# A change to a kernel

A Trainium2 kernel in raw Bass. Each change is traced through the code before it is run; then its result is given, and at the end why.

## The inputs

From the reference program:

~~~python
D_MODEL = 1024
BATCH = 1
SEQ = 256
DEPTH = 2
HEAD_DIM = 64
N_HEADS = 4
BRANCH_WIDTH = N_HEADS * HEAD_DIM
N_BRANCHES = 4
Q_BLOCK = 128
RMS_EPS = 1e-6
DSW_PATTERNS = ((128, 1), (512, 4), (2048, 16))
MLA_Q_RANK = 192
MLA_KV_RANK = 128
MLA_NOPE_DIM = 64
MLA_ROPE_DIM = 32
MLA_V_DIM = 64
ROPE_THETA = 10000.0
NSA_CMP_BLOCK = 32
NSA_CMP_STRIDE = 16
NSA_CMP_HIDDEN = 128
NSA_SEL_BLOCK = 64
NSA_TOP_N = 16
NSA_WINDOW = 512
NSA_KV_DIM = 64
NSA_FORCE_SCORE = 1e9
N_ALIBI_HEADS = 8
D_IN = sum(w for _, w in IN_SPLITS)
N_MIXERS = 2
N_ATTN_LAYERS = (DEPTH + 1) // 2
N_RWKV_LAYERS = DEPTH // 2
DA_HEADS = 8
DA_HEAD_DIM = D_MODEL // (2 * DA_HEADS)
DA_QBLOCK = 128
RMS_EPS_2 = 1e-5
RW_HEAD = 64
RW_HEADS = D_MODEL // RW_HEAD
RW_DECAY_LORA = max(32, int(round(1.8 * D_MODEL ** 0.5 / 32)) * 32)
RW_AAA_LORA = max(32, int(round(1.8 * D_MODEL ** 0.5 / 32)) * 32)
RW_MV_LORA = max(32, int(round(1.3 * D_MODEL ** 0.5 / 32)) * 32)
RW_GN_EPS = 64e-5
MOE_GROUPS = 4
def setup_inputs(seed=0):
    out = dict(first_inputs(seed))
    for name, value in second_inputs(seed + 1).items():
        if name != "x":
            out[name + "_2"] = value
    return out
def setup_inputs(seed=0):
    import zlib
    import numpy as np
    out = dict(_drawn_inputs(seed))
    spreads = {}
    factors = {'mla_q_norm': 7.563,
     'mla_kv_norm': 4.418,
     'nsa_b1': 8.0,
     'nsa_b2': 6.786,
     'b_merge': 8.0,
     'attn_subln_g_2': 6.259,
     'rw_w1_2': 8.0,
     'rw_w2_2': 8.0,
     'rw_a0_2': 5.66,
     'rw_k_k_2': 8.0,
     'rw_k_a_2': 7.034,
     'rw_lnx_g_2': 22.492,
     'rw_lnx_b_2': 24.318,
     'moe_rg_b_2': 8.0,
     'moe_re_b_2': 8.0}
    for name, (base, spread) in spreads.items():
        noise = np.random.default_rng([zlib.crc32(name.encode()), seed]).standard_normal(out[name].shape)
        drawn = base * np.exp(spread * noise) if base else spread * noise
        out[name] = __import__('jax').numpy.asarray(drawn.astype(out[name].dtype))
    for name, factor in factors.items():
        out[name] = (out[name] * factor).astype(out[name].dtype)
    return out
~~~

## The kernel

This version passes the check below. Parts that the changes do not touch are left out, as marked.

~~~python
import math
from contextlib import ExitStack
import numpy as np
import concourse.bass as bass
from concourse import mybir
F = mybir.dt.float32
ALU = mybir.AluOpType
ACT = mybir.ActivationFunctionType
AX = mybir.AxisListType.X
ADD, SUB, MUL, MAX, MIN = ALU.add, ALU.subtract, ALU.mult, ALU.max, ALU.min
P = 128
S = 256
D = 1024
NT = 2
KT = 8
# ... lines 16 to 18 left out
CAP = 32
# ... lines 20 to 24 left out
def tables():
# ... lines 26 to 29 left out
    cnt = np.zeros((S, S))
# ... lines 31 to 36 left out
        for tt in range(NT):
# ... lines 38 to 40 left out
    per_tile("bc", np.stack([np.where(dist >= 0, -sl_c[h] * dist, NEG) for h in HORD]))
# ... lines 42 to 47 left out
    for tt in range(NT):
# ... lines 49 to 58 left out
    out["idn"] = np.eye(P)
    i = np.arange(P)
    out["upp"] = (i[:, None] > i[None, :]).astype(float)
    out["one"] = np.ones((P, P))
    out["hnd32"] = (i[:, None] // 64 == np.arange(32)[None, :]).astype(float)
    out["dnh"] = (i[:, None] % 32 == i[None, :] // 64).astype(float)
    out["hnd"] = (i[:, None] // 64 == np.arange(2)[None, :]).astype(float)
    a, b = i[:, None] % 64, np.arange(64)[None, :]
    out["mlt"] = (a < b).astype(float)
    out["mle"] = (a <= b).astype(float)
    out["m16"] = ((a < b) & (a // 16 == b // 16)).astype(float)
    out["n16"] = ((a > b) & (a // 16 == b // 16)).astype(float)
    out["m32"] = ((a < b) & (a // 16 != b // 16) & (a // 32 == b // 32)).astype(float)
    out["n32"] = ((a > b) & (a // 16 != b // 16) & (a // 32 == b // 32)).astype(float)
    out["m64"] = ((a < b) & (a // 32 != b // 32)).astype(float)
    out["n64"] = ((a > b) & (a // 32 != b // 32)).astype(float)
# ... lines 75 to 81 stand in the diff
FIRST_TABLES = ("ba0", "ba1", "bc0", "bc1", "cm0", "cm1", "st0", "cos", "sin", "upp")
class Done:
    def __init__(self, sem):
        self.sem, self.n, self.at, self.known = sem, 0, {}, False
    def one(self, name=None):
        self.n += 1
# ... lines 88 to 90 left out
    def to(self, count, name=None):
        by, self.n = count - self.n, count
        assert by > 0
        if name is not None:
            self.name(name)
        return self.sem, by
    def name(self, name):
        assert not self.known or self.at[name] == self.n, (name, self.at[name], self.n)
        self.at[name] = self.n
    def __call__(self, name):
        return self.sem, self.at[name] if self.known else 1
    def all(self):
# ... lines 103 to 115 left out
class Slots:
# ... lines 117 to 130 left out
    def last(self, name):
        self.of[name] = len(self.tiles) - 1
        return self.tiles[-1]
    def __call__(self, name):
        return self.tiles[self.of.get(name, 0)]
class Chunks:
    def __init__(self, sems):
        self.sems, self.at = sems, {}
    def landed(self, name):
        k, _, count = self.at.get(name, (0, None, 16))
        return self.sems[k], count
# ... lines 142 to 145 left out
def bc(ap, shape):
    return ap.to_broadcast(shape)
# ... lines 148 to 159 left out
def memory(nc, T, out, ctx):
    m = Memory()
    tabs = tables()
    def sb(name, w, parts=P):
        return ctx.enter_context(nc.sbuf_tensor(name, [parts, w], F))[:, :]
# ... lines 165 to 167 left out
    m.dve, m.act, m.pool, m.pe = Done(sem("dve_done")), Done(sem("act_done")), Done(sem("pool_done")), Done(sem("pe_done"))
    m.engines = (m.dve, m.act, m.pool, m.pe)
    m.ps = Slots([ctx.enter_context(nc.psum_tensor(f"ps{i}", [P, 1024], F))[:, :] for i in range(4)])
    m.ring = [sb(f"ring{i}", SLOT) for i in range(RING)]
    m.w = Chunks([sem(f"ring_landed{i}") for i in range(RING + MORE)])
    m.x_landed, m.consts_landed, m.first_landed = sem("x_landed"), sem("consts_landed"), sem("first_landed")
    m.rows_landed, m.stored = sem("rows_landed"), sem("stored")
    m.n_rows = 0
    m.x = sb("x", 2 * D).rearrange("p (t d) -> p t d", t=NT)
    m.hb = sb("hb", 2 * D).rearrange("p (t d) -> p t d", t=NT)
# ... lines 178 to 189 stand in the diff
    m.tcom = sb("tcom", sum(tabs[k].shape[1] for k in common))
    o = 0
    for k in common:
        tab[k] = m.tcom[:, o:o + tabs[k].shape[1]]
        o += tabs[k].shape[1]
    for t in range(NT):
        tab[f"cz{t}"] = sb(f"cz{t}", tabs[f"cz{t}"].shape[1])
    m.idn = tab["idn"]
    m.vec = sb("vec", T["vecs"].shape[1])
    m.row = sb("row", T["rows"].shape[1])
    m.rw36 = sb("rw36", 2 * KT * 36).rearrange("p (l k n) -> p l k n", l=2, k=KT)
    m.lnr = sb("lnr", 2 * D).rearrange("p (a d) -> p a d", a=2)
# ... lines 202 to 216 left out
        tab[k] = carve(tabs[k].shape[1])
# ... lines 218 to 235 left out
    at[0] = z0
    f.cq = carve(704).rearrange("p (t n) -> p t n", t=NT)
    f.cT = carve(768).rearrange("p (k s) -> p k s", k=3)
    at[0] = z0
    f.blk, f.kcv = carve(960).rearrange("p (q a n) -> p q a n", q=32, a=2), carve(256)
    at[0] = b0
# ... lines 242 to 244 left out
    at[0] = b0
# ... lines 246 to 248 left out
    at[0] = b0 + 512
    f.ob = carve(512).rearrange("p (t n) -> p t n", t=NT)
    f.sp, f.lg = [m.Sb[1], m.Sb[0]], [m.Pb[1], m.Pb[0]]
    at[0] = 0
# ... lines 253 to 259 left out
    at[0] = 0
    e = m.moe = Memory()
    e.acc = m.mT.rearrange("p k s -> p (k s)").rearrange("p (t d) -> p t d", t=NT)
    e.gates, e.sel, e.pos = (carve(64).rearrange("p (t n) -> p t n", t=NT) for _ in range(3))
    e.flag, e.flag2 = (carve(16).bitcast(mybir.dt.int32) for _ in range(2))
    e.pad = carve(1)
    e.xe = [carve(1024) for _ in range(2)]
    e.ogT = [carve(512) for _ in range(2)]
    e.oh = carve(256)
    scratch = at[0]
# ... lines 270 to 280 stand in the diff
    e.lo = carve(72).rearrange("p (t n) -> p t n", t=NT)
    e.ex, e.eq, e.k1, e.k2 = (carve(64).rearrange("p (t n) -> p t n", t=NT) for _ in range(4))
    e.mx, e.gp, e.ix, e.m1, e.m2 = (carve(2) for _ in range(5))
    e.g_oh = carve(8).rearrange("p (t n) -> p t n", t=NT)
    e.em, e.e2 = (carve(64).rearrange("p (t n) -> p t n", t=NT) for _ in range(2))
    at[0] = 0
# ... lines 287 to 289 left out
    r.rT, r.kT, r.kk, r.aT, r.Lc = (big() for _ in range(5))
# ... lines 291 to 294 left out
    mark = at[0]
    r.xx, r.xa, r.lw = (big() for _ in range(3))
    r.xb, r.xc = m.mT, m.hb.rearrange("p t d -> p (t d)").rearrange("p (k s) -> p k s", k=KT)
    r.loT, r.om = carve(256), carve(8)
    r.bT, r.aa = r.aT, r.kk
    at[0] = mark
    r.own = [carve(1024) for _ in range(6)]
    r.mu, r.va = ([carve(16) for _ in range(2)] for _ in range(2))
    r.S = [None, r.st.rearrange("p k n -> p (k n)"), tab["cz1"][:, 0:512], tab["cz1"][:, 512:1024]]
    return m
def tensor_program(t, m):
    pe, act, dve, pool = m.pe, m.act, m.dve, m.pool
    tab, idn, hT, x = m.tab, m.idn, m.hT, m.x
    ps = m.ps
    ps.restart()
    def mm(lst, name=None):
        for n, (o, l, r, first, last) in enumerate(lst):
            i = t.matmul(o, l, r, start=first, stop=last, skip_group_check=True)
            if n == len(lst) - 1:
                i.then_inc(*pe.one(name))
    def mm_to(lst, count, name):
        for n, (o, l, r, first, last) in enumerate(lst):
            i = t.matmul(o, l, r, start=first, stop=last, skip_group_check=True)
            if n == len(lst) - 1:
                i.then_inc(*pe.to(count, name))
    def tr(lst, name=None):
        for n, (o, a, e) in enumerate(lst):
            i = t.transpose(o, a, e)
            if n == len(lst) - 1:
                i.then_inc(*pe.one(name))
    def tile(name, *free):
        p, old = ps.take(name, *free)
        for engine, done in old:
            t.wait_ge(*engine(done))
        return p
# ... lines 330 to 336 left out
    def attn(T, score, vals, *ready):
# ... lines 338 to 350 left out
        def values():
            for i in (1, 0):
                p = tile(f"{T} pv{i}", (dve, f"{T} o{i}"))
                t.wait_ge(*act(f"{T} pt{i}"))
# ... lines 355 to 362 left out
    def first_layer(l):
        f, L = m.first, f"l{l} "
        qT, kT, v, gates = f.qT, f.kT, f.v, []
# ... lines 366 to 368 left out
        def tok_major(name, wn, w, kw, c0, *free):
            p = tile(L + name, *free)
            o = p.rearrange("p (t n) -> p t n", t=NT)
            t.wait_ge(*m.w.landed(L + wn))
            mm(proj_tok(hT, wcols(m.w(L + wn), KT, kw), KT, [o[:, i, 0:w] for i in range(NT)], slice(c0, c0 + w)), L + name)
        def heads_T(name, wn, kw, c0, n, *free):
            p = tile(L + name, *free)
            t.wait_ge(*m.w.landed(L + wn))
            mm(proj_T(wcols(m.w(L + wn), KT, kw), hT, KT,
                      [(p[:, i * 256:(i + 1) * 256], slice(c0 + i * P, c0 + (i + 1) * P)) for i in range(2 * n)]), L + name)
        def fill(n=2):
            for _ in range(n):
# ... lines 381 to 385 left out
                t.wait_ge(*m.w.landed(wn))
# ... lines 387 to 399 left out
        def merge(b):
            wn = L + f"branch{b}"
            w = wcols(m.w(wn), 2, D)
            for half in range(2):
                name = L + f"merge{b}{half}"
                p = tile(name, (dve, name + " out"))
                t.wait_ge(*m.w.landed(wn))
# ... lines 407 to 414 left out
        lst = proj_tok(hT, wcols(m.w(L + "in1"), KT, 512), KT, [o[:, i, :] for i in range(NT)], slice(0, 512))
        t.wait_ge(*m.w.landed(L + "in1"))
# ... lines 417 to 443 left out
        lst = []
# ... lines 445 to 455 left out
        lst = []
# ... lines 457 to 480 left out
        t.wait_ge(*m.w.landed(L + "in4"))
        lst = [(p[:, 0:256], wv[:, k, 0:128], hT[:, k, :], k == 0, k == 7) for k in range(KT)]
# ... lines 483 to 490 left out
        lst = []
# ... lines 492 to 504 left out
        t.wait_ge(*m.w.landed(L + "nsa1"))
# ... lines 506 to 518 left out
        lst = [(p[64 * hh:64 * hh + 64, 0:32], m.w2n[l][:, 0, :], f.hid[:, 0, :], True, True) for hh in range(2)]
# ... lines 520 to 536 left out
        for i in (1, 0):
            p = tile(L + f"n pv{i}", (dve, L + f"n o{i}"))
            t.wait_ge(*act(L + f"n pt{i}"))
# ... lines 540 to 557 left out
        sp, lst = f.sp, []
# ... lines 559 to 569 left out
        lst = []
# ... lines 571 to 583 left out
        for i in range(NT):
            p = tile(L + f"out{i}", (dve, L + f"x{i}"))
            ws = [wcols(m.w(L + f"wout{half}"), KT, 512) for half in range(2)]
            for half in range(2):
                t.wait_ge(*m.w.landed(L + f"wout{half}"))
# ... lines 589 to 597 left out
    def product(n, srcT, i, part, ks):
        name = f"{n} out{i}"
        if ks[0] == 0:
            tile(name, (dve, f"{n} ln{i}"))
            ps.held.add(ps.of[name])
            for half in range(2):
                t.wait_ge(*m.w.landed(f"{n} wo{half}"))
# ... lines 605 to 621 left out
    def diff_attention():
        d = m.diff
        units = [(g, i) for g in range(4) for i in (1, 0)]
        def opened(n, part, *free):
            if part == 0:
                tile(n, *free)
                ps.held.add(ps.of[n])
                t.wait_ge(*m.w.landed(n))
# ... lines 630 to 651 left out
        def back(g, i):
            n = f"da{g}{i} "
            a = (d.Sb, d.S2)[g % 2][i][:, 0:2 * P * (i + 1)]
            p = tile(n + "tr", (act, n + "pt"))
# ... lines 656 to 658 left out
            t.wait_ge(*act(n + "pt"))
# ... lines 660 to 710 left out
    def moe(l):
        e, M = m.moe, f"moe{l} "
# ... lines 713 to 721 left out
        psum = ps.tiles
        pg, pt = psum[2], psum[3]
# ... lines 724 to 735 left out
        for half in range(2):
            gather(psum[0][:, 512 * half:512 * half + 512], half, M + f"first gather{half}")
        t.wait_ge(*dve(M + "0 places"))
        gates_T(psum[1][:, 0:512], M + "first gatesT")
        for pr in range(E // 2):
            N, N0, N1 = M + f"{pr} ", M + f"{pr - 1} ", M + f"{pr + 1} "
            wg, wd = [N + f"gu{q}" for q in range(4)], [N + f"dn{q}" for q in range(2)]
            gv, dv = ([wcols(m.w(w), 2, 2 * D) for w in ws] for ws in (wg, wd))
            before = m.pe.n
# ... lines 745 to 747 left out
            with t.If(many != 0):
                most = t.value_load(e.flag2[0:1, pr:pr + 1], min_val=0, max_val=1)
                with t.If(most != 0):
                    t.wait_ge(*dve(N + "all in"))
                    t.wait_ge(*act(N + "all in"))
                    for w in wg:
                        t.wait_ge(*m.w.landed(w))
                    for a in range(2):
                        bufs = (psum[0], psum[1]) if a else (pg, pt)
                        lst = [(dst[:, n * 256:(n + 1) * 256], gv[k // 2][:, k % 2, a * D + c * 512 + n * P:a * D + c * 512 + (n + 1) * P],
# ... lines 758 to 764 stand in the diff
                    next_four(pr, pg, N + "f ")
                    for w in wd:
                        t.wait_ge(*m.w.landed(w))
                    t.wait_ge(*dve(N + "f hid1"))
                    for a in range(2):
                        h3 = e.hid[a].rearrange("p (k s) -> p k s", k=4)
                        if a:
                            t.wait_ge(*act(N1 + "all in"))
                            t.wait_ge(*dve(N + "f xe"))
                        for i in range(NT):
                            buf = (pg, pt)[i] if a else psum[i]
                            lst = [(buf[:, n * 512:(n + 1) * 512], h3[:, k, i * P:(i + 1) * P],
# ... lines 777 to 823 stand in the diff
                if pr:
                    t.wait_ge(*act(N0 + "s gu"))
                else:
                    t.wait_ge(*act(N + "all in"))
                if pr == 0:
                    t.wait_ge(*dve(M + "first xe"))
                elif pr % 2 == 0:
                    t.wait_ge(*dve(N0 + "s xe"))
                for q in range(4):
# ... lines 833 to 839 stand in the diff
                next_four(pr, pt, N + "s ")
                t.wait_ge(*dve(N + "s hs"))
                for q in range(2):
# ... lines 843 to 856 stand in the diff
        ps.free = [((dve, M + "experts"), (act, M + "experts"))] * 4
        pe.name(M + "end")
        t.wait_ge(*dve(M + "end"))
        t.wait_ge(*act(M + "end"))
    def rwkv():
        r = m.rw
        B = blocks(m)
        for half, n in enumerate(("rw in0", "rw in1")):
            p = tile(n, (dve if half else act, n + " out"))
            tr([(p[:, (k % 4) * 256 + i * P:(k % 4) * 256 + i * P + P], x[:, i, k * P:(k + 1) * P], idn)
                for k in range(4 * half, 4 * half + 4) for i in range(NT)], n)
        def proj(name, ready, src):
            for half in range(2):
                n = f"rw {name}{half}"
                p = tile(n, (act, n))
                t.wait_ge(*m.w.landed(n))
# ... lines 873 to 879 left out
        t.wait_ge(*m.w.landed("rw lora1"))
# ... lines 881 to 884 left out
        for base, n_ in ((0, "lw"), (64, "aT")):
            for half in range(2):
# ... lines 887 to 889 left out
                t.wait_ge(*m.w.landed("rw lora2"))
# ... lines 891 to 900 left out
        lst = [(p[:, 0:256], lv[:, k, 128:256], r.xb[:, k, :], k == 0, k == 7) for k in range(KT)]
# ... lines 902 to 909 left out
        sg = r.xx[:, 2:4, :]
# ... lines 911 to 919 left out
        def values(half):
# ... lines 921 to 923 left out
            t.wait_ge(*m.w.landed(n))
# ... lines 925 to 945 left out
        def tokens(i, n, src):
# ... lines 947 to 950 left out
        t.wait_ge(*dve("rw kk out"))
# ... lines 952 to 955 left out
        for i in range(NT):
            t.wait_ge(*dve(f"rw{i} D out"))
# ... lines 958 to 1088 left out
def vector_program(v, m):
    pe, act, dve, pool = m.pe, m.act, m.dve, m.pool
    tab, x, ps, sml, vcol, rrow = m.tab, m.x, m.ps, m.sml, m.vcol, m.rrow
    def after_own():
        if dve.n:
            v.wait_ge(*dve.all())
    def tt(o, a, b, op, name=None):
        after_own()
        v.tensor_tensor(o, a, b, op).then_inc(*dve.one(name))
    def ts(o, a, s1, s2, op0, op1, name=None):
        after_own()
        if op1 is None:
            v.tensor_scalar(o, a, s1, None, op0).then_inc(*dve.one(name))
        else:
            v.tensor_scalar(o, a, s1, s2, op0, op1).then_inc(*dve.one(name))
    def stt(o, a, s, b, op0, op1, name=None):
        after_own()
        v.scalar_tensor_tensor(out=o, in0=a, scalar=s, in1=b, op0=op0, op1=op1).then_inc(*dve.one(name))
    def red(o, a, op, name=None):
        after_own()
        v.tensor_reduce(o, a, AX, op).then_inc(*dve.one(name))
    def rec(o, a, name=None):
        after_own()
        v.reciprocal(o, a).then_inc(*dve.one(name))
    def cp(o, a, name=None):
        after_own()
        v.tensor_copy(o, a).then_inc(*dve.one(name))
    def ms(o, val, name=None):
        after_own()
        v.memset(o, val).then_inc(*dve.one(name))
# ... lines 1119 to 1166 left out
    def first_layer(l):
# ... lines 1168 to 1172 left out
        def merge(b):
            for half in range(2):
                n = L + f"merge{b}{half}"
                sg = f.sgates[b][:, 1024 * half:1024 * half + 1024]
# ... lines 1177 to 1223 left out
        x1, x2 = qk[:, :, 0:16], qk[:, :, 16:32]
# ... lines 1225 to 1382 left out
    def diff_attention():
# ... lines 1384 to 1395 left out
        def front(g, i):
            n = f"da{g}{i}"
            if g > 1:
                v.wait_ge(*pe(f"da{g - 2}{i} tr"))
# ... lines 1400 to 1448 left out
    def route(l, i):
        e, M = m.moe, f"moe{l} "
        lo, eq, em, e2 = e.lo[:, i], e.eq[:, i], e.em[:, i], e.e2[:, i]
# ... lines 1452 to 1472 left out
        e, M = m.moe, f"moe{l} "
        tt(e.ex[:, :, 0:4], e.lo[:, :, 0:4], bc(e.mx.unsqueeze(2), [P, 2, 4]), SUB)
        tt(e.m2, e.m2, e.m1, SUB, M + "gates in")
    def gates_of(l):
        e, M = m.moe, f"moe{l} "
# ... lines 1478 to 1480 left out
        v.wait_ge(*act(M + "gates exp"))
# ... lines 1482 to 1490 left out
    def moe(l):
        e, M = m.moe, f"moe{l} "
        acc, pos, gates, psum = e.acc, e.pos, e.gates, ps.tiles
        ts(pos, e.sel, -1000.0, 1000.0, MUL, ADD)
        gate_in(l)
        pg, pt = psum[2], psum[3]
        oh4 = e.oh.rearrange("p (t e n) -> p t e n", t=NT, e=4)
        io = tab["ios"][:, 0:CAP]
        def places(four, name=None):
            if four < E // 4:
# ... lines 1501 to 1505 left out
                for q in range(2):
                    og5 = e.og[q].rearrange("p (t h e n) -> p t h e n", t=NT, h=2, e=2)
                    e2 = slice(4 * four + 2 * q, 4 * four + 2 * q + 2)
                    for h in range(2):
                        tt(og5[:, :, h], oh4[:, :, 2 * q:2 * q + 2, :], bc(gates[:, :, e2].unsqueeze(3), [P, 2, 2, CAP]), MUL,
                           name if q and h else None)
        def next_four(pr, buf, way):
            if pr // 2 + 1 < E // 4:
                v.wait_ge(*pe(way + "gather"))
                cp(e.xe[(pr // 2 + 1) % 2][:, 512 * (pr % 2):512 * (pr % 2) + 512], buf[:, 0:512])
                if pr % 2:
                    v.wait_ge(*pe(way + "gatesT"))
                    places(pr // 2 + 2)
            dve.name(way + "xe")
        p = ps(M + "count")
# ... lines 1521 to 1527 stand in the diff
            gates_of(l)
        v.wait_ge(*pe(M + "count"))
        tt(pos, pos, p[:, 0:64].rearrange("p (t n) -> p t n", t=NT), ADD)
        places(0, M + "0 places")
        v.wait_ge(*pool(M + "acc zero"))
        v.wait_ge(*pe(M + "first gather1"))
        cp(e.xe[0][:, 512:1024], psum[0][:, 512:1024], M + "first xe")
        v.wait_ge(*pe(M + "first gatesT"))
        places(1)
        dve.name(M + "0 all in")
        for pr in range(E // 2):
            N, N1 = M + f"{pr} ", M + f"{pr + 1} "
            before = dve.n
# ... lines 1541 to 1543 left out
            with v.If(many != 0):
                most = v.value_load(e.flag2[0:1, pr:pr + 1], min_val=0, max_val=1)
                with v.If(most != 0):
                    for a in range(2):
                        bufs = (psum[0], psum[1]) if a else (pg, pt)
                        v.wait_ge(*act(N + f"f sig{a}"))
                        tt(e.hid[a], e.hid[a], bufs[0], MUL)
                        tt(e.hid[a], e.hid[a], bufs[1], MUL, N + f"f hid{a}")
                    next_four(pr, pg, N + "f ")
                    for a in range(2):
                        for i in range(NT):
                            buf = (pg, pt)[i] if a else psum[i]
                            g = gates[:, i, 2 * pr + a:2 * pr + a + 1]
                            if a and i:
# ... lines 1558 to 1587 stand in the diff
                v.wait_ge(*act(N + "s sig"))
                tt(e.sg, e.sg, g5[:, :, :, 0], MUL)
                tt(e.hs, e.sg, g5[:, :, :, 1], MUL, N + "s hs")
                next_four(pr, pt, N + "s ")
                v.wait_ge(*pe(N + "s back0"))
# ... lines 1593 to 1599 stand in the diff
        v.wait_ge(*pe(M + "end"))
        v.wait_ge(*act(M + "end"))
    def rwkv():
        r = m.rw
        hT, xx, kT, kk, aT, Lc, lw, rT = m.hT, r.xx, r.kT, r.kk, r.aT, r.Lc, r.lw, r.rT
        B = blocks(m)
# ... lines 1606 to 1608 left out
        ts(xx[:, :, 0:1], hT[:, :, 0:1], -1.0, None, MUL, None)
        tt(xx[:, :, 1:S], hT[:, :, 0:S - 1], hT[:, :, 1:S], SUB)
        def mix(i, dst):
            for k in range(KT):
                stt(dst[:, k, :], xx[:, k, :], vcol("mu", 8 * i + k), hT[:, k, :], MUL, ADD, f"rw mix{i}" if k == KT - 1 else None)
# ... lines 1614 to 1620 left out
        v.wait_ge(*act("rw kk"))
# ... lines 1622 to 1631 left out
        for k in range(KT):
            after_own()
            v.tensor_tensor_scan(Lc[:, k, :], tab["rst"], lw[:, k, :], 0.0, MUL, ADD).then_inc(*dve.one())
# ... lines 1635 to 1641 left out
        for n0 in range(0, 4, 2):
            v.wait_ge(*pe(f"rw kk{n0}"))
# ... lines 1644 to 1655 left out
        v.wait_ge(*act("rw e2"))
# ... lines 1657 to 1756 left out
def scalar_program(s, m):
    pe, act, dve = m.pe, m.act, m.dve
    T, tab, x, ps, sml, vcol = m.T, m.tab, m.x, m.ps, m.sml, m.vcol
    def after_own():
        if act.n:
            s.wait_ge(*act.all())
    def fn(o, a, f, name=None, bias=None, scale=1.0, acc=None):
        after_own()
        k = {"scale": scale}
        if bias is not None:
            k["bias"] = bias
        if acc is not None:
            k["accum_out"] = acc
        s.activation(o, a, f, **k).then_inc(*act.one(name))
    def cp(o, a, name=None):
        after_own()
        s.activation(o, a, ACT.Copy).then_inc(*act.one(name))
# ... lines 1774 to 1795 left out
    def first_layer(l):
        f, L, gates = m.first, f"l{l} ", []
# ... lines 1798 to 1817 left out
        def powers(T, was):
            for i in (1, 0):
                if was:
                    s.wait_ge(*pe(f"{was} tr{i}"))
                exps(str(i), T, m.Sb[i], m.Pb[i], P * (i + 1))
        def turned(T):
            for i in (1, 0):
                s.wait_ge(*pe(f"{T} tr{i}"))
# ... lines 1826 to 1873 left out
        for i in (1, 0):
            s.wait_ge(*pe(L + f"s tr{i}"))
            exps(str(i), L + "n", m.Sb[i], m.Pb[i], 32)
        heads_out("d q", ((f.qT, "d qT"),))
        for i in (1, 0):
            s.wait_ge(*pe(L + f"n tr{i}"))
# ... lines 1880 to 1924 left out
    def diff_attention():
# ... lines 1926 to 1943 left out
        def back(g, i):
            n = f"da{g}{i} "
            s.wait_ge(*pe(n + "tr"))
            cp(d.PTb[i][:, 0:2 * P * (i + 1)], ps(n + "tr")[:, 0:2 * P * (i + 1)], n + "pt")
# ... lines 1948 to 1990 left out
    def moe(l):
        e, M = m.moe, f"moe{l} "
        psum = ps.tiles
        g4 = e.ex[:, :, 0:4]
        s.wait_ge(*dve(M + "gates in"))
        fn(g4, g4, ACT.Exp)
        fn(e.m2, e.m2, ACT.Exp, M + "gates exp")
        pg, pt = psum[2], psum[3]
# ... lines 1999 to 2002 left out
        def last(o, a, count, name):
            after_own()
            s.activation(o, a, ACT.Copy).then_inc(*act.to(count, name))
        s.wait_ge(*pe(M + "first gather0"))
        cp(e.xe[0][:, 0:512], psum[0][:, 0:512])
        s.wait_ge(*pe(M + "first gatesT"))
        cp(e.ogT[0], psum[1][:, 0:512])
        act.name(M + "0 all in")
        for pr in range(E // 2):
            N, N1 = M + f"{pr} ", M + f"{pr + 1} "
            before = act.n
# ... lines 2014 to 2016 left out
            with s.If(many != 0):
                most = s.value_load(e.flag2[0:1, pr:pr + 1], min_val=0, max_val=1)
                with s.If(most != 0):
                    for a in range(2):
                        bufs = (psum[0], psum[1]) if a else (pg, pt)
                        s.wait_ge(*pe(N + ("gu3" if a else "f gu0")))
# ... lines 2023 to 2045 stand in the diff
                s.wait_ge(*pe(N + "gu3"))
                cp(e.gu, pg[:, 0:512], N + "s gu")
                s.wait_ge(*pe(N + "s guT"))
# ... lines 2049 to 2055 stand in the diff
        s.wait_ge(*pe(M + "end"))
        s.wait_ge(*dve(M + "end"))
    def rwkv():
        r = m.rw
        B = blocks(m)
        s.wait_ge(*pe("rw in0"))
        cp(m.hT[:, 0:4, :], ps("rw in0").rearrange("p (k s) -> p k s", k=4), "rw in0 out")
        def proj_out(name, dst):
            for half in range(2):
                n = f"rw {name}{half}"
                s.wait_ge(*pe(n))
                cp(dst[:, 4 * half:4 * half + 4, :], ps(n).rearrange("p (k s) -> p k s", k=4), n)
# ... lines 2068 to 2075 left out
        for n_, dst, bias in (("lw", r.lw, "w0"), ("aT", r.aT, "a0")):
# ... lines 2077 to 2083 left out
        ln, sg = r.xx[:, 0:2, :], r.xx[:, 2:4, :]
# ... lines 2085 to 2100 left out
        for half in range(2):
# ... lines 2102 to 2104 left out
        def out(i, n, dst, mark=" out"):
# ... lines 2106 to 2161 left out
def gpsimd_program(g, m):
# ... lines 2163 to 2167 left out
    for l in range(L1):
# ... lines 2169 to 2171 left out
        g.memset(m.first.blk.rearrange("p q a n -> p (q a n)"), 0.0).then_inc(*pool.one(L + "blk zero"))
# ... lines 2173 to 2176 left out
    for l in range(2):
        M = f"moe{l} "
# ... lines 2179 to 2182 left out
        g.memset(m.moe.acc, 0.0).then_inc(*pool.one(M + "acc zero"))
        g.wait_ge(*dve(M + "experts"))
        rows(2 if l == 0 else 5)
        if l == 0:
            g.wait_ge(*dve(M + "end"))
            rows(4)
            for i in range(NT):
                d = blocks(m)[i]
                for src, dst in (("n", "Y"), ("d", "X")):
                    g.wait_ge(*dve(f"rw{i} {src}"))
                    if pool.n:
                        g.wait_ge(*pool.all())
                    g.tensor_tensor(u3(d[dst]), u3(d[src]), bc(m.tab["i64"].unsqueeze(1), [P, 16, 64]), ADD).then_inc(
# ... lines 2196 to 2198 left out
def sync_program(y, m):
# ... lines 2200 to 2211 left out
        m.w.at[name] = (k, ring[k], 16 * count[k])
# ... lines 2213 to 2217 left out
    def pieces(name, freed, *parts):
        k = slot(name, freed)
        for dst, src in parts:
            count[k] += 1
            y.dma_start(dst(ring[k]), src).then_inc(m.w.sems[k], 16)
        landing(k, name)
    def first_tables():
        n = 0
        for dst, src in ((m.row, T["rows"]), (m.tfirst, T["tfirst"]), (m.tab["cz0"], T["cz0"]), (m.tab["cz1"], T["cz1"])):
            y.dma_start(dst, src).then_inc(m.first_landed, 16)
# ... lines 2228 to 2231 left out
        for l in range(L1):
            for dst, src in ((m.w_uq[l][:, 0], T["mla_w_uq"][l, 0:P]), (m.w_uq[l][0:64, 1], T["mla_w_uq"][l, P:192]),
                             (m.w_ukv[l], T["mla_w_ukv"][l]), (m.w2n[l], T["nsa_w2"][l].rearrange("a p n -> p a n")),
                             (m.posT[l], T["pos"][l])):
                y.dma_start(dst, src).then_inc(m.first_landed, 16)
# ... lines 2237 to 2273 left out
        for half in range(2):
# ... lines 2275 to 2278 left out
    for half in range(2):
        cols(f"da wo{half}", T["attn_w_o_2"][0], 512 * half, 512, "da out0")
    def experts(l, was):
        M = f"moe{l} "
# ... lines 2283 to 2285 left out
        for pr in range(E // 2):
# ... lines 2287 to 2294 left out
    for half in range(2):
# ... lines 2296 to 2299 left out
    for half in range(2):
        cols(f"rw r{half}", wr[0], 512 * half, 512, f"rw r{half}")
    for half in range(2):
# ... lines 2303 to 2307 left out
    for half in range(2):
# ... lines 2309 to 2362 left out
    return np.concatenate(out, axis=2).reshape(*lead, P, -1)
# ... lines 2364 to 2417 left out
~~~

## The check

Each version is built for the chip and then run in the instruction-level simulator with its race detector on. The run must end, and the outputs must be finite and agree with the reference within bounds. A version can fail by a data race, a semaphore race, a deadlock, NaN or inf, wrong values, a read of memory that it has not written, or a refusal by the build. The simulator fills memory that was never written with NaN and refuses most reads of bytes that still belong to an earlier tile.

## Change 1, to the kernel above

~~~diff
--- before.py
+++ after.py
@@ -75,7 +75,7 @@
     out["mgt"] = (a > b).astype(float)
     out["i64"] = (a == b).astype(float)
     out["rog"] = np.tile(1000.0 - np.arange(4.0), (P, 1))
-    out["ios"] = np.tile(np.arange(64.0), (P, 1))
+    out["ios"] = np.tile(np.arange(96.0), (P, 1))
     out["roe"] = np.tile(1000.0 - np.arange(32.0), (P, 1))
     out["rst"] = np.tile((np.arange(S) % 64 != 0).astype(float), (P, 1))
     return {k: np.ascontiguousarray(v, np.float32) for k, v in out.items()}
@@ -178,12 +178,12 @@
     m.hT = sb("hT", 2 * D).rearrange("p (k s) -> p k s", k=KT)
     m.mT = sb("mT", 2 * D).rearrange("p (k s) -> p k s", k=KT)
     m.small, m.small_at, m.small_next = sb("small", 256), {}, 0
-    arena = m.arena = sb("arena", 21900)
+    arena = m.arena = sb("arena", 21868)
     at = [0]
     def carve(w):
         a = arena[:, at[0]:at[0] + w]
         at[0] += w
-        assert at[0] <= 21900, at[0]
+        assert at[0] <= 21868, at[0]
         return a
     tab = m.tab = {}
     common = [k for k in tabs if k not in FIRST_TABLES and k[0:2] != "cz"]
@@ -270,11 +270,13 @@
     e.gu, e.yb = carve(512), carve(512)
     e.hs, e.sg = (carve(256).rearrange("p (k a n) -> p k a n", k=4, a=2) for _ in range(2))
     e.hid = [m.hb[:, a, :] for a in range(2)]
-    e.x2 = m.hb[:, 0, 0:512].rearrange("p (k e n) -> p k e n", k=KT, e=2)
-    e.gu2, e.yb2 = m.hb[:, 0, 512:1024], m.hb[:, 1, 0:512]
-    e.hs2, e.sg2 = (m.hb[:, 1, 512 + 256 * i:768 + 256 * i].rearrange("p (k a n) -> p k a n", k=4, a=2) for i in range(2))
+    e.x2 = m.hb[:, 0, :]
+    e.gu2, e.yb2 = [tab["cz0"], tab["cz1"][:, 0:512]], [m.hb[:, 1, 0:512], tab["cz1"][:, 512:1024]]
+    own = [m.hb[:, 1, 512 + 256 * i:768 + 256 * i] for i in range(2)] + [carve(256), tab["cz1"][:, 0:256]]
+    e.hs2, e.sg2 = ([b.rearrange("p (k a n) -> p k a n", k=4, a=2) for b in own[i::2]] for i in range(2))
     long_ = m.lnr.rearrange("p a d -> p (a d)")
-    e.oh2, e.og2, e.ogT2 = long_[:, 0:128], long_[:, 512:768], long_[:, 1024:1280]
+    e.oh2 = long_[:, 0:256]
+    e.og2, e.ogT2 = ([long_[:, o + 256 * i:o + 256 + 256 * i] for i in range(2)] for o in (512, 1024))
     e.og = [long_[:, 1536 + 256 * i:1792 + 256 * i] for i in range(2)]
     e.lent = [carve(SLOT) for _ in range(MORE)]
     at[0] = scratch
@@ -758,7 +760,7 @@
                                 hT[:, k, :], k == 0, k == KT - 1)
                                for c, dst in enumerate(bufs) for n in range(4) for k in range(KT)]
                         if a:
-                            mm_to(lst, before + 11, N + "gu3")
+                            mm_to(lst, before + 14, N + "gu3")
                         else:
                             mm(lst, N + "f gu0")
                     t.wait_ge(*dve(N + "f hid0"))
@@ -777,47 +779,89 @@
                                     dv[k // 2][:, k % 2, a * D + n * 512:a * D + (n + 1) * 512], k == 0, k == 3)
                                    for n in range(2) for k in range(4)]
                             if a and i:
-                                mm_to(lst, before + 30, N + "out")
+                                mm_to(lst, before + 44, N + "out")
                             else:
                                 mm(lst, N + f"f down{a}{i}")
                     t.wait_ge(*dve(N1 + "all in"))
                 with t.Else():
                     pe.n = before
                     four, q2 = pr // 2 % 2, pr % 2
+                    x2 = e.x2.rearrange("p (k r e n) -> p k r e n", k=KT, r=2, e=2)
+                    xs = [e.xe[four].rearrange("p (k e n) -> p k e n", k=KT, e=4)[:, :, 2 * q2:2 * q2 + 2], x2[:, :, 0], x2[:, :, 1]]
+                    hs, yb = (e.hs, *e.hs2), (e.yb, *e.yb2)
+                    ogT = (e.ogT[four][:, 256 * q2:256 * q2 + 256], *e.ogT2)
+                    pgu = (pg[:, 0:512], pg[:, 512:1024], psum[0][:, 0:512])
+                    pdn = (psum[1][:, 0:512], psum[1][:, 512:1024], pg[:, 0:512])
+                    def gu_round(r, q):
+                        return [(pgu[r][64 * a + 32 * c:64 * a + 32 * c + 32, :], xs[r][:, 2 * q + kk, a, :],
+                                 gv[q][:, kk, a * D + c * 512:a * D + (c + 1) * 512], q + kk == 0, q == 3 and kk == 1)
+                                for kk in range(2) for a in range(2) for c in range(2)]
+                    def dn_round(r, q):
+                        return [(pdn[r][64 * n + 32 * a:64 * n + 32 * a + 32, :], hs[r][:, 2 * q + kk, a, :],
+                                 dv[q][:, kk, a * D + n * 512:a * D + (n + 1) * 512], q + kk == 0, q + kk == 2)
+                                for kk in range(2) for n in range(2) for a in range(2)]
+                    if pr:
+                        t.wait_ge(*act(N0 + "s gu"))
+                    else:
+                        t.wait_ge(*act(N + "all in"))
+                    if pr == 0:
+                        t.wait_ge(*dve(M + "first xe"))
+                    elif pr % 2 == 0:
+                        t.wait_ge(*dve(N0 + "s xe"))
+                    for q in range(2):
+                        t.wait_ge(*m.w.landed(wg[q]))
+                        mm(gu_round(0, q))
                     t.wait_ge(*dve(N + "m places"))
                     t.wait_ge(*act(N + "all in"))
-                    xs = [e.xe[four].rearrange("p (k e n) -> p k e n", k=KT, e=4)[:, :, 2 * q2:2 * q2 + 2], e.x2]
-                    hs, yb = (e.hs, e.hs2), (e.yb, e.yb2)
-                    ogT = (e.ogT[four][:, 256 * q2:256 * q2 + 256], e.ogT2)
-                    lst = [(psum[1][:, k * 64:(k + 1) * 64], x[:, i, k * P:(k + 1) * P], e.oh2[:, i * 64:(i + 1) * 64], i == 0, i == 1)
-                           for k in range(KT) for i in range(NT)]
-                    lst += [(psum[1][:, 512 + i * P:512 + (i + 1) * P], e.og2[:, i * P:(i + 1) * P], idn, True, True) for i in range(NT)]
-                    mm(lst, N + "m tokens")
-                    t.wait_ge(*act(N + "m x"))
+                    for half in range(2):
+                        mm([(psum[1][:, k * P:(k + 1) * P], x[:, i, k * P:(k + 1) * P], e.oh2[:, i * P:(i + 1) * P], i == 0, i == 1)
+                            for k in range(4 * half, 4 * half + 4) for i in range(NT)], N + f"m tokens{half}")
+                    tr([(pt[:, (2 * r + i) * P:(2 * r + i + 1) * P], e.og2[r][:, i * P:(i + 1) * P], idn)
+                        for r in range(2) for i in range(NT)], N + "m placesT")
                     for q in range(4):
                         t.wait_ge(*m.w.landed(wg[q]))
-                        mm_to([(pg[64 * a + 32 * c:64 * a + 32 * c + 32, 512 * r:512 * r + 512], xs[r][:, 2 * q + kk, a, :],
-                                gv[q][:, kk, a * D + c * 512:a * D + (c + 1) * 512], q + kk == 0, q == 3 and kk == 1)
-                               for kk in range(2) for r in range(2) for a in range(2) for c in range(2)], before + 8 + q, N + f"gu{q}")
-                    t.wait_ge(*act(N + "m gu"))
-                    tr([(psum[0][:, (4 * r + k) * P:(4 * r + k + 1) * P], g[:, k * P:(k + 1) * P], idn)
-                        for r, g in enumerate((e.gu, e.gu2)) for k in range(4)], N + "m guT")
+                        if q == 0:
+                            t.wait_ge(*act(N + "m x"))
+                        if q == 2:
+                            t.wait_ge(*dve(N + "m x"))
+                        if q < 3:
+                            mm_to([o for r in range(1 if q < 2 else 0, 3) for o in gu_round(r, q)], before + 8 + q, N + f"gu{q}")
+                    for r in range(3):
+                        if r < 2:
+                            mm(gu_round(r, 3), N + f"m gu{r}")
+                        else:
+                            mm_to(gu_round(r, 3), before + 14, N + "gu3")
+                    dst = (psum[0][:, 512:1024], psum[1][:, 0:512], psum[1][:, 512:1024])
+                    for r, g in enumerate((e.gu, *e.gu2)):
+                        t.wait_ge(*(dve if r == 1 else act)(N + f"m gu{r} out"))
+                        tr([(dst[r][:, k * P:(k + 1) * P], g[:, k * P:(k + 1) * P], idn) for k in range(4)], N + f"m guT{r}")
                     next_four(pr, pt, N + "m ")
-                    t.wait_ge(*dve(N + "m hs"))
                     for q in range(2):
                         t.wait_ge(*m.w.landed(wd[q]))
-                        mm_to([(psum[1][64 * n + 32 * a:64 * n + 32 * a + 32, 512 * r:512 * r + 512], hs[r][:, 2 * q + kk, a, :],
-                                dv[q][:, kk, a * D + n * 512:a * D + (n + 1) * 512], q + kk == 0, q + kk == 2)
-                               for kk in range(2) for r in range(2) for n in range(2) for a in range(2)], before + 20 + q, N + f"dn{q}")
-                    t.wait_ge(*act(N1 + "all in"))
-                    for i, buf in enumerate((psum[0], pg)):
-                        lst = [(buf[:, n * 512:(n + 1) * 512], ogT[r][64 * n:64 * n + 64, i * P:(i + 1) * P], yb[r][64 * n:64 * n + 64, :],
-                                r == 0, r == 1) for r in range(2) for n in range(2)]
-                        if i:
-                            mm_to(lst, before + 30, N + "out")
-                        else:
-                            mm(lst, N + "m back0")
-                    t.wait_ge(*dve(N1 + "all in"))
+                        for r in range(3):
+                            if q == 0:
+                                t.wait_ge(*dve(N + f"m hs{r}"))
+                            if q == 0 and r == 2:
+                                mm_to(dn_round(r, q), before + 26, N + "dn0")
+                            elif q == 0:
+                                mm(dn_round(r, q))
+                            elif r < 2:
+                                mm(dn_round(r, q), N + f"m dn{r}")
+                            else:
+                                mm_to(dn_round(r, q), before + 32, N + "dn1")
+                    for i, buf in enumerate((psum[0], psum[1])):
+                        for r in range(3):
+                            if i == 0:
+                                t.wait_ge(*(dve if r == 1 else act)(N + f"m yb{r}" if r < 2 else N1 + "all in"))
+                            lst = [(buf[:, n * 512:(n + 1) * 512], ogT[r][64 * n:64 * n + 64, i * P:(i + 1) * P], yb[r][64 * n:64 * n + 64, :],
+                                    r == 0, r == 2) for n in range(2)]
+                            if r < 2:
+                                mm(lst)
+                            elif i:
+                                mm_to(lst, before + 44, N + "out")
+                            else:
+                                mm(lst, N + "m back0")
+                    t.wait_ge(*dve(N + "m xe"))
             with t.Else():
                 pe.n = before
                 xp = e.xe[pr // 2 % 2].rearrange("p (k e n) -> p k e n", k=KT, e=4)
@@ -833,7 +877,7 @@
                     t.wait_ge(*m.w.landed(wg[q]))
                     mm_to([(pg[64 * a + 32 * c:64 * a + 32 * c + 32, 0:512], xp[:, 2 * q + kk, 2 * (pr % 2) + a, :],
                             gv[q][:, kk, a * D + c * 512:a * D + (c + 1) * 512], q + kk == 0, q == 3 and kk == 1)
-                           for kk in range(2) for a in range(2) for c in range(2)], before + 8 + q, N + f"gu{q}")
+                           for kk in range(2) for a in range(2) for c in range(2)], before + (8, 9, 10, 14)[q], N + f"gu{q}")
                 t.wait_ge(*dve(N + "all in"))
                 t.wait_ge(*act(N + "s gu"))
                 tr([(psum[0][:, k * P:(k + 1) * P], e.gu[:, k * P:(k + 1) * P], idn) for k in range(4)], N + "s guT")
@@ -843,14 +887,14 @@
                     t.wait_ge(*m.w.landed(wd[q]))
                     mm_to([(psum[0][64 * n + 32 * a:64 * n + 32 * a + 32, 512:1024], e.hs[:, 2 * q + kk, a, :],
                             dv[q][:, kk, a * D + n * 512:a * D + (n + 1) * 512], q + kk == 0, q + kk == 2)
-                           for kk in range(2) for n in range(2) for a in range(2)], before + 20 + q, N + f"dn{q}")
+                           for kk in range(2) for n in range(2) for a in range(2)], before + 26 + 6 * q, N + f"dn{q}")
                 t.wait_ge(*act(N1 + "all in"))
                 ogT = e.ogT[pr // 2 % 2][:, 256 * (pr % 2):256 * (pr % 2) + 256]
                 for i, buf in enumerate((psum[1], psum[0])):
                     lst = [(buf[:, n * 512:(n + 1) * 512], ogT[64 * n:64 * n + 64, i * P:(i + 1) * P], e.yb[64 * n:64 * n + 64, :],
                             True, True) for n in range(2)]
                     if i:
-                        mm_to(lst, before + 30, N + "out")
+                        mm_to(lst, before + 44, N + "out")
                     else:
                         mm(lst, N + "s back0")
         ps.restart()
@@ -1521,7 +1565,7 @@
         def behind_oh():
             cnt, cnt2 = sml(M + "cnt", 16), sml(M + "cnt2", 16)
             red(cnt, p[:, 64:96].rearrange("p (q a) -> p q a", a=2), MAX, M + "count")
-            ts(cnt2, cnt, 2 * CAP + 0.5, None, ALU.is_gt, None)
+            ts(cnt2, cnt, 3 * CAP + 0.5, None, ALU.is_gt, None)
             cp(e.flag2, cnt2)
             ts(cnt, cnt, CAP + 0.5, None, ALU.is_gt, None)
             cp(e.flag, cnt, M + "flags")
@@ -1558,30 +1602,39 @@
                                 v.wait_ge(*pe(N + "out"))
                                 after_own()
                                 v.scalar_tensor_tensor(out=acc[:, i, :], in0=buf, scalar=g, in1=acc[:, i, :],
-                                                       op0=MUL, op1=ADD).then_inc(*dve.to(before + 20, N1 + "all in"))
+                                                       op0=MUL, op1=ADD).then_inc(*dve.to(before + 26, N1 + "all in"))
                             else:
                                 v.wait_ge(*pe(N + f"f down{a}{i}"))
                                 stt(acc[:, i, :], buf, g, acc[:, i, :], MUL, ADD)
                 with v.Else():
                     dve.n = before
                     e2 = slice(2 * pr, 2 * pr + 2)
-                    oh24 = e.oh2.rearrange("p (t e n) -> p t e n", t=NT, e=2)
-                    og25 = e.og2.rearrange("p (t h e n) -> p t h e n", t=NT, h=2, e=2)
-                    io2 = tab["ios"][:, CAP:2 * CAP]
-                    tt(oh24, bc(pos[:, :, e2].unsqueeze(3), [P, 2, 2, CAP]), bc(io2.unsqueeze(1).unsqueeze(1), [P, 2, 2, CAP]), ALU.is_equal)
-                    for h in range(2):
-                        tt(og25[:, :, h], oh24, bc(gates[:, :, e2].unsqueeze(3), [P, 2, 2, CAP]), MUL, N + "m places" if h else None)
-                    v.wait_ge(*act(N + "m sig"))
-                    for r, (sg, hs) in enumerate(((e.sg, e.hs), (e.sg2, e.hs2))):
-                        g5 = psum[0][:, 512 * r:512 * r + 512].rearrange("p (k a c n) -> p k a c n", k=4, a=2, c=2)
+                    oh25 = e.oh2.rearrange("p (t r e n) -> p t r e n", t=NT, r=2, e=2)
+                    for r in range(2):
+                        io2 = tab["ios"][:, CAP * (r + 1):CAP * (r + 2)]
+                        tt(oh25[:, :, r], bc(pos[:, :, e2].unsqueeze(3), [P, 2, 2, CAP]), bc(io2.unsqueeze(1).unsqueeze(1), [P, 2, 2, CAP]), ALU.is_equal)
+                    for r in range(2):
+                        og25 = e.og2[r].rearrange("p (t h e n) -> p t h e n", t=NT, h=2, e=2)
+                        for h in range(2):
+                            tt(og25[:, :, h], oh25[:, :, r], bc(gates[:, :, e2].unsqueeze(3), [P, 2, 2, CAP]), MUL, N + "m places" if r and h else None)
+                    v.wait_ge(*pe(N + "m tokens1"))
+                    cp(e.x2[:, 512:1024], psum[1][:, 512:1024], N + "m x")
+                    v.wait_ge(*pe(N + "m gu1"))
+                    cp(e.gu2[0], pg[:, 512:1024], N + "m gu1 out")
+                    src = (psum[0][:, 512:1024], psum[1][:, 0:512], psum[1][:, 512:1024])
+                    for r, (sg, hs) in enumerate(((e.sg, e.hs), *zip(e.sg2, e.hs2))):
+                        g5 = src[r].rearrange("p (k a c n) -> p k a c n", k=4, a=2, c=2)
+                        v.wait_ge(*act(N + f"m sig{r}"))
                         tt(sg, sg, g5[:, :, :, 0], MUL)
-                        tt(hs, sg, g5[:, :, :, 1], MUL, N + "m hs" if r else None)
+                        tt(hs, sg, g5[:, :, :, 1], MUL, N + f"m hs{r}")
                     next_four(pr, pt, N + "m ")
+                    v.wait_ge(*pe(N + "m dn1"))
+                    cp(e.yb2[0], psum[1][:, 512:1024], N + "m yb1")
                     v.wait_ge(*pe(N + "m back0"))
                     tt(acc[:, 0, :], acc[:, 0, :], psum[0], ADD)
                     v.wait_ge(*pe(N + "out"))
                     after_own()
-                    v.tensor_tensor(acc[:, 1, :], acc[:, 1, :], pg, ADD).then_inc(*dve.to(before + 20, N1 + "all in"))
+                    v.tensor_tensor(acc[:, 1, :], acc[:, 1, :], psum[1], ADD).then_inc(*dve.to(before + 26, N1 + "all in"))
             with v.Else():
                 dve.n = before
                 g5 = psum[0][:, 0:512].rearrange("p (k a c n) -> p k a c n", k=4, a=2, c=2)
@@ -1593,7 +1646,7 @@
                 tt(acc[:, 0, :], acc[:, 0, :], psum[1], ADD)
                 v.wait_ge(*pe(N + "out"))
                 after_own()
-                v.tensor_tensor(acc[:, 1, :], acc[:, 1, :], psum[0], ADD).then_inc(*dve.to(before + 20, N1 + "all in"))
+                v.tensor_tensor(acc[:, 1, :], acc[:, 1, :], psum[0], ADD).then_inc(*dve.to(before + 26, N1 + "all in"))
         dve.name(M + "experts")
         layer_norm(M, lambda i: acc[:, i, :], 2 if l == 0 else 5, (0, 1), lambda i: M + f"ln{i}")
         dve.name(M + "end")
@@ -2023,23 +2076,28 @@
                         s.wait_ge(*dve(N + "f hid0" if a else N + "all in"))
                         fn(e.hid[a], bufs[0], ACT.Sigmoid, N + f"f sig{a}")
                     next_four(pr, pg, N + "f ")
-                    last(e.pad[0:1], tab["one"][0:1, 0:1], before + 12, N1 + "all in")
+                    last(e.pad[0:1], tab["one"][0:1, 0:1], before + 15, N1 + "all in")
                 with s.Else():
                     act.n = before
-                    s.wait_ge(*pe(N + "m tokens"))
-                    cp(e.x2, psum[1][:, 0:512].rearrange("p (k e n) -> p k e n", k=KT, e=2))
-                    cp(e.ogT2, psum[1][:, 512:768], N + "m x")
+                    s.wait_ge(*pe(N + "m tokens0"))
+                    cp(e.x2[:, 0:512], psum[1][:, 0:512], N + "m x")
+                    s.wait_ge(*pe(N + "m placesT"))
+                    cp(e.ogT2[0], pt[:, 0:256])
+                    cp(e.ogT2[1], pt[:, 256:512])
+                    s.wait_ge(*pe(N + "m gu0"))
+                    cp(e.gu, pg[:, 0:512], N + "m gu0 out")
                     s.wait_ge(*pe(N + "gu3"))
-                    cp(e.gu, pg[:, 0:512])
-                    cp(e.gu2, pg[:, 512:1024], N + "m gu")
-                    s.wait_ge(*pe(N + "m guT"))
-                    for r, sg in enumerate((e.sg, e.sg2)):
-                        g5 = psum[0][:, 512 * r:512 * r + 512].rearrange("p (k a c n) -> p k a c n", k=4, a=2, c=2)
-                        fn(sg, g5[:, :, :, 0], ACT.Sigmoid, N + "m sig" if r else None)
+                    cp(e.gu2[1], psum[0][:, 0:512], N + "m gu2 out")
+                    src = (psum[0][:, 512:1024], psum[1][:, 0:512], psum[1][:, 512:1024])
+                    for r, sg in enumerate((e.sg, *e.sg2)):
+                        g5 = src[r].rearrange("p (k a c n) -> p k a c n", k=4, a=2, c=2)
+                        s.wait_ge(*pe(N + f"m guT{r}"))
+                        fn(sg, g5[:, :, :, 0], ACT.Sigmoid, N + f"m sig{r}")
                     next_four(pr, pt, N + "m ")
+                    s.wait_ge(*pe(N + "m dn0"))
+                    cp(e.yb, psum[1][:, 0:512], N + "m yb0")
                     s.wait_ge(*pe(N + "dn1"))
-                    cp(e.yb, psum[1][:, 0:512])
-                    last(e.yb2, psum[1][:, 512:1024], before + 12, N1 + "all in")
+                    last(e.yb2[1], pg[:, 0:512], before + 15, N1 + "all in")
             with s.Else():
                 act.n = before
                 g5 = psum[0][:, 0:512].rearrange("p (k a c n) -> p k a c n", k=4, a=2, c=2)
@@ -2049,7 +2107,7 @@
                 fn(e.sg, g5[:, :, :, 0], ACT.Sigmoid, N + "s sig")
                 next_four(pr, pt, N + "s ")
                 s.wait_ge(*pe(N + "dn1"))
-                last(e.yb, psum[0][:, 512:1024], before + 12, N1 + "all in")
+                last(e.yb, psum[0][:, 512:1024], before + 15, N1 + "all in")
         act.name(M + "experts")
         layer_norm(M, (0, 1))
         act.name(M + "end")
~~~

### Trace

1. Hunks in order.
 - `ios` goes from 64 to 96 columns, and the arena from 21900 to 21868 floats.
 - `x2`, `gu2`, `yb2`, `hs2`, `sg2`, `oh2`, `og2`, `ogT2` are resized over `hb`, `lnr`, `cz0`, `cz1` and one new `carve(256)`.
 - In the PE full path, the targets become `gu3` +14 and `out` +44.
 - The PE middle path is rewritten for three rounds over `psum[0]`, `psum[1]`, `pg`, `pt`. Its end wait becomes `m xe`.
 - In the PE single path, the targets become 8, 9, 10, 14, 26, 32, 44.
 - DVE: the `flag2` threshold becomes 96.5, the middle path is rewritten, and the end target is +26.
 - ACT: the middle path is rewritten, and the end target is +15.

2. Space. `ios` adds 32 floats to `tcom` and the arena loses 32, so the two cancel. Before `lent`, the expert carving is 192+32+1+2048+1024+256 = 3553, then 1024+512+256, giving 5345. `SLOT` and `MORE` are on left-out lines. With 4096 (the width of a `gu` weight) and 4, the end would be 21729, under 21868. That total cannot be confirmed, but nothing contradicts it.

3. Do the new buffers alias harmfully? `own[0::2]` gives `hs2 = [hb1 512:768, carve]`, and `own[1::2]` gives `sg2 = [hb1 768:1024, cz1 0:256]`. `gu2[1]` is `cz1[:, 0:512]`, so `sg2[1]` overlaps it. ACT writes `sg2[1]` only after `s.wait_ge(*pe(N + f"m guT{r}"))` with r=2, when the transposes of `gu2[1]` have been read. In `lnr`, `oh2` takes 0:256, `og2` 512:1024, `ogT2` 1024:1536 and `og` 1536:2048, all disjoint. `cz1` already holds RWKV state in `r.S`. The width and later use of `cz0` are not printed.

4. PE counts in the middle path, from `before`.
 - Early round 0 gives 1 and 2; tokens 3 and 4; placesT 5; then 8, 9, 10.
 - `m gu0` 11, `m gu1` 12, `gu3` 14, guT 15 to 17.
 - `next_four` waits on DVE show `gather` and perhaps `gatesT`, so about 19. Two down rounds give 21, then 26.
 - `m dn0` 27, `m dn1` 28, `dn1` 32. Back rounds give 33, 34, 35, then 36, 37, 44.
 Every `by` is positive. The full path has 14, about 16, 19, then 44, so `dn0` at 26 is not met early.

5. DVE and ACT counts. DVE: places 6, `m x` 7, gu1 8, the three rounds 14, `next_four` about 6 more for 20, yb1 21, acc 22, then 26. ACT: 1, 3, 4, 5, sigmoids 8, about 9, yb0 10, then 15. Both stay below the targets. Shared names (`gu3` 14, `dn1` 32) agree across the branches.

6. Does the early gate/up overwrite live `pg`? After a previous middle path, ACT's `last(e.yb2[1], pg[:, 0:512], ...)` carries N1 `all in`, which PE waited for before its last back round. After a previous single path, `s gu` covers it; after a full path, `dve(N1 + "all in")` does. `s xe` alone could be met early by a previous middle pair, but `t.wait_ge(*dve(N + "m xe"))` at that pair's end covers the gathered tokens.

7. The end wait on DVE `all in` has gone. Who protects the accumulator reads of `psum[0]` and `psum[1]`? The next middle path waits for its own `m places`, later on DVE. The next single path waits for `all in` before guT. Both come before those banks are written.

8. Tokens. `oh2` per token tile is (r e n) = 128 columns, and `x2` is (k r e n) = 1024. ACT copies k 0..3 and DVE k 4..7. PE waits for ACT at q=0 and for DVE at q=2, where k=4 is first read for rounds 1 and 2. `pt` column `(2r+i)*128` matches `pt[:, 256r:256r+256]`. Slices are consistent.

9. The transposes of gate/up. `dst = (psum[0][:, 512:1024], psum[1][:, 0:512], psum[1][:, 512:1024])`. Before guT1, `psum[1]` bank 0 was last read by ACT's `m x` copy, which precedes `m gu0 out`. Before guT2, bank 1 was read by DVE's `m x`, which precedes `m gu1 out`. Writes here are covered.

10. The down product. `pdn = (psum[1][:, 0:512], psum[1][:, 512:1024], pg[:, 0:512])`. Question: are the transposed rounds in `psum[1]` finished with when these are written?
 - PE at q=0, r=0 executes `t.wait_ge(*dve(N + "m hs0"))` and then `dn_round(0, 0)`, whose outputs are the four quadrants of `psum[1][:, 0:512]`.
 - `m hs0` is DVE's second multiply of round 0, reading `psum[0][:, 512:1024]`.
 - After it DVE waits for `m sig1` and executes `tt(sg, sg, g5[:, :, :, 0], MUL)` and the `hs` multiply with `g5` on `src[1] = psum[1][:, 0:512]`. Those two reads come after `m hs0` on DVE.
 - ACT's `fn(sg, g5[:, :, :, 0], ACT.Sigmoid, N + "m sig1")` reads the same bank and is not implied by `m hs0` either.
 So the first down matmul with its start flag overwrites guT1 with nothing ordering it after those reads.

11. Could something between close it? Between guT2 and this wait stand `next_four(pr, pt, N + "m ")` and the `wd[0]` landing wait. The landing wait says nothing about DVE. PE's `next_four` body is left out. It is shared with `s ` and `f `, and DVE's counterpart waits for its gather before naming `xe`. In the last four experts, DVE's version only records a name. A general helper taking `way` shows no sign of waiting for `m hs1`, and PE waits for `m hs1` explicitly later, at r=1. No printed line closes the pair.

12. Same at r=1: `dn_round(1, 0)` writes `psum[1][:, 512:1024]` after `m hs1`, while ACT's sig2 and DVE's round 2 read guT2 there. Round 2 writes `pg[:, 0:512]`, copied out at `m gu0 out`, and is sound. The Trainium skill's PSUM page says two engines touching one bank and quadrant at once raise a collision and give wrong data, with no arbitration in hardware; a semaphore guard by bank is required.

13. The back product. `psum[0]` held guT0 and gu2, both finished by `m hs2`. `psum[1]` at i=1 needs `yb0`, `yb1` copied: PE waited for ACT and DVE at i=0. Those are covered. No wait cycle appears among PE, ACT and DVE.

14. Weighing. Counts, slices and buffer aliases hold as far as printed. The unordered PE write to `psum[1]` bank 0 against DVE's and ACT's round 1 reads exists in every pair whose fuller expert has 33 to 96 tokens, counts that 256 tokens with scaled router biases should give. The race detector should report it before any value is compared. Wrong hidden values would be the second symptom. The remaining doubt is the unprinted `next_four` body.

Verdict before the run: it fails with a data race (chance of passing: 12 in 100).

### Result

The version failed with a data race.

~~~text
PsumBankConflict: PSUM bank conflict (core 0): PE WRITE(ps1) and the earlier DVE READ(ps1) both use PSUM bank 2, partitions 0-31, and nothing orders them: the earlier instruction is DVE instruction #595 and engine PE is only synchronized with DVE instructions through #594.
Prior Instruction I-28620 : DVE TensorTensor wait:S[dve_done]>=816 out=[dt.float32@hb_set+1792:[[2048, 128], [1, 256]]] in=[dt.float32@hb_set+1792:[[2048, 128], [1, 256]], dt.float32@ps1_set:[[1024, 128], [64, 8], [1, 32]]] op=AluOpType.mult  update:S[dve_done]++1
Current Instruction I-13406 :  PE Matmult wait:S[dve_done]>=816 out=[dt.float32@ps1_set:[[1024, 32], [1, 512]]] in=[dt.float32@arena_set+5345:[[21868, 128], [1, 512]], dt.float32@arena_set+4577:[[21868, 128], [1, 32]]] start_tensor_calc=True stop_tensor_calc=False tile_size=(128, 32) tile_position=(0, 0) 
~~~

## Trying a fix

Step 10 found it: the PE write is `dn_round(0, 0)` into `ps1`, bank 2, behind `m hs0` (816); DVE #595 is round 1's first multiply. Step 12 names the twin at r=1. PE must await the multiply of the round whose transpose the bank holds.

~~~diff
--- before.py
+++ after.py
@@ -841,5 +841,5 @@
                         for r in range(3):
                             if q == 0:
-                                t.wait_ge(*dve(N + f"m hs{r}"))
+                                t.wait_ge(*dve(N + f"m hs{min(r + 1, 2)}"))
                             if q == 0 and r == 2:
                                 mm_to(dn_round(r, q), before + 26, N + "dn0")
~~~

Round 0 now waits for `m hs1` and round 1 for `m hs2`; DVE reaches each only after the matching ACT sigmoid, so both readers are ordered before the write. All three transposes precede the waits on PE, so no cycle appears, and no count or space moves. The remaining risk is a fault later in the pair, or in the reuse of `cz0` and `cz1`, that the first one hid. Chance of passing: 83 in 100.

The patched version passed the check.

The pass confirms the pair that the message named. At r=1 no message had shown a conflict, and that wait was not tested alone. The patch cures the fault, but gives up the overlap of each of the first two down rounds with the next round's multiplies. Moving those outputs in `pdn` to drained banks, together with the copies that read them, would be another way. The patched version was not run on a chip.

## Why change 1 failed

A wait on one multiply orders only what DVE did, and what DVE had itself waited for, up to it, and PSUM has to be guarded by bank and quadrant, as the Trainium skill's page "PSUM — Partial Sum Buffer" says. Before the change both transposed rounds lay in `psum[0]`, the down products went to `psum[1]`, and one `m hs` covered both.

A chip could be harmed as well (not run): a start matmul that comes early overwrites unread values, and the same page says that engines meeting in one bank and quadrant raise a hardware error and that colliding reads mostly get wrong data.

The trace in hindsight. The verdict was right, and steps 10 and 12 decided it. The doubt in step 11 about the unprinted PE `next_four` was settled by the message, which shows PE synchronized only through #594.

Step 12's second overlap, at r=1, was not reported, since the run stopped at the first. The code shows it, and the patched version orders it too.

Step 2 guessed `SLOT` and `MORE`; the build went through, and the message puts the first buffer after the expert carving at 5345, as step 2 counted. The `next_four` increments in steps 4 and 5 also rested on left-out lines.

To carry over. When one combined wait is split into a wait per round, or the buffers that it guards move, check each round's PSUM output bank and quadrants against the inputs that later rounds still have to read on every other engine.
